# A change to a kernel

A Trainium2 kernel in Tile. Each change is traced through the code before it is run; then its result is given, and at the end why.

## The inputs

From the reference program:

~~~python
D_MODEL = 1024
BATCH = 1
SEQ = 256
DEPTH = 2
CHUNK = 64
Q_BLOCK = 128
N_MIXERS = 2
N_RET_LAYERS = (DEPTH + 1) // 2
N_DIFF_LAYERS = DEPTH // 2
MIX_WIDTH = D_MODEL
MEM_LEN = 256
MEM_HEADS = 4
MEM_HEAD_DIM = 64
MEM_WIDTH = MEM_HEADS * MEM_HEAD_DIM
MAIN_WIDTH = MIX_WIDTH - MEM_WIDTH
RET_HEADS = 6
RET_V_DIM = MAIN_WIDTH // RET_HEADS
RET_QK_DIM = RET_V_DIM // 2
DIFF_HEADS = 6
DIFF_HEAD_DIM = MAIN_WIDTH // (2 * DIFF_HEADS)
DIFF_V_DIM = 2 * DIFF_HEAD_DIM
IN_WIDTH = 3 * MAIN_WIDTH + MEM_WIDTH
FFN_DIM = -(-8 * D_MODEL // (3 * 256)) * 256
EPS = 1e-6
DEPTH_2 = 1
N_MEM = 256
GDN_HEAD_DIM = 128
GDN_WIDTH = D_MODEL
GDN_HEADS = GDN_WIDTH // GDN_HEAD_DIM
CONV_WIDTH = 4
GLA_HEADS = 4
GLA_KEY_WIDTH = D_MODEL // 2
GLA_VAL_WIDTH = D_MODEL
GLA_KEY_DIM = GLA_KEY_WIDTH // GLA_HEADS
GLA_VAL_DIM = GLA_VAL_WIDTH // GLA_HEADS
GLA_GATE_RANK = 16
GLA_GATE_TAU = 16.0
XATTN_HEADS = 4
XATTN_HEAD_DIM = D_MODEL // XATTN_HEADS
D_FF = 4 * D_MODEL
NORM_EPS = 1e-6
def setup_inputs(seed=0):
    out = dict(first_inputs(seed))
    for name, value in second_inputs(seed + 1).items():
        if name != "x":
            out[name + "_2"] = value
    return out
def setup_inputs(seed=0):
    import zlib
    import numpy as np
    out = dict(_drawn_inputs(seed))
    spreads = {}
    factors = {'mem_norm_w': 8.0,
     'mem_q_norm_w': 8.0,
     'mem_k_norm_w': 8.0,
     'ret_gn_w': 3.988,
     'diff_q_norm_w': 5.066,
     'diff_k_norm_w': 5.361,
     'diff_lambda_q2': 8.0,
     'diff_subln_w': 5.332,
     'norm_mix_g_2': 4.913,
     'gdn_norm_g_2': 8.0,
     'gla_b_gate_2': 6.62,
     'gla_norm_g_2': 8.0,
     'norm_xattn_g_2': 8.0,
     'norm_mem_g_2': 8.0,
     'norm_mlp_g_2': 16.616,
     'norm_final_g_2': 8.102}
    for name, (base, spread) in spreads.items():
        noise = np.random.default_rng([zlib.crc32(name.encode()), seed]).standard_normal(out[name].shape)
        drawn = base * np.exp(spread * noise) if base else spread * noise
        out[name] = __import__('jax').numpy.asarray(drawn.astype(out[name].dtype))
    for name, factor in factors.items():
        out[name] = (out[name] * factor).astype(out[name].dtype)
    return out
~~~

## The kernel

This version passes the check below. Parts that the changes do not touch are left out, as marked.

~~~python
import math
from contextlib import ExitStack
import numpy as np
import concourse.bass as bass
import concourse.tile as tile
from concourse import mybir
from concourse._compat import with_exitstack
F32 = mybir.dt.float32
F32R = mybir.dt.float32r
U32 = mybir.dt.uint32
AF = mybir.ActivationFunctionType
ALU = mybir.AluOpType
AX = mybir.AxisListType
PSUM = bass.MemoryType.PSUM
P = 128
D = 1024
S = 256
EPS = 1e-6
BIG = 1e30
FFN = 2816
LAMBDA_INIT = 0.8 - 0.6 * math.exp(-0.3 * 1)
_WEIGHTS = ['w_in', 'w_out', 'w_mem_kv', 'w_gate_up', 'w_down', 'w_in_2', 'w_branch_gdn_2', 'w_branch_gla_2', 'w_out_2',
            'xattn_wq_2', 'xattn_wk_2', 'xattn_wv_2', 'xattn_wo_2', 'mlp_w1_2', 'mlp_w2_2', 'norm_final_g_2']
_OUTS = [((1, 256, 1024), 'float32')]
_COLS = {}
class _Pack:
    def __init__(self):
        self.parts, self.at = [], 0
    def put(self, name, a):
        a = np.ascontiguousarray(a, np.float32).reshape(P, -1)
        _COLS[name] = (self.at, a.shape[1])
        self.at += a.shape[1]
        self.parts.append(a)
def _pack(inputs):
    pk = _Pack()
    put = pk.put
    f = lambda n: np.asarray(inputs[n])
    col = lambda a: a.reshape(-1, P).T
    twice = lambda a: np.concatenate([a, a], -1).T
    every = lambda a: np.broadcast_to(a.reshape(1, -1), (P, a.size))
    i = np.arange(P)
    for name, n in (('attn', 'attn_norm_w'), ('ffn', 'ffn_norm_w'), ('mem', 'mem_norm_w'), ('mem2', 'norm_mem_g_2'),
                    ('mix', 'norm_mix_g_2'), ('xat', 'norm_xattn_g_2'), ('mlp', 'norm_mlp_g_2'), ('ret', 'ret_gn_w'),
                    ('sub', 'diff_subln_w'), ('gdn', 'gdn_norm_g_2'), ('gla', 'gla_norm_g_2'), ('conv', 'gdn_conv_w_2')):
        put(name, col(f(n)))
    for name, n in (('mq', 'mem_q_norm_w'), ('mk', 'mem_k_norm_w'), ('dq', 'diff_q_norm_w'), ('dk', 'diff_k_norm_w')):
        put(name, twice(f(n)))
    put('ident', np.eye(P))
    put('mhalf', np.full((P, 32), -0.5))
    _COLS['_first'] = (0, pk.at)
    put('ones', np.ones((P, P)))
    put('tri', i[:, None] <= i[None, :])
    put('btri', (i[:, None] <= i[None, :]) & (i[:, None] // 64 == i[None, :] // 64))
    put('after', i[:, None] > i[None, :])
    put('blk16', i[:, None] // 16 == np.arange(8)[None, :])
    c = np.arange(64)
    put('lv16', (i[:, None] // 32 == c[None, :] // 16) & (i[:, None] % 32 >= 16))
    s = np.arange(S)
    dist = np.abs(s[:, None] - s[None, :]).astype(np.float32)
    masked = s[None, :] // 64 > s[:, None] // 64
    md = np.where(masked, np.float32(BIG), dist)
    put('md0', md[:P, :P])
    put('md1', md[P:, :])
    put('alog', every(f('gdn_a_log_2')))
    put('dtb', every(f('gdn_dt_bias_2')))
    _COLS['_persist'] = (0, pk.at)
    put('lam', np.concatenate([every(f('diff_lambda_' + n)) for n in ('q1', 'k1', 'q2', 'k2')], 1))
    w = f('w_in_2')[0]
    gw = np.concatenate([w[:, 7184:7200], w[:, 4096:4112]], 1)
    put('gate_w', gw.reshape(8, P, 32).transpose(1, 0, 2))
    put('gate_w2', np.concatenate([f('gla_w_gate2_2')[0], f('gla_b_gate_2'), np.zeros((P - 17, 512), np.float32)], 0))
    lg = np.log(np.float32(1.0) - np.float32(2.0) ** (np.float32(-5.0) - np.arange(6, dtype=np.float32)))
    for h in range(6):
        d = np.where(masked, np.float32(0), np.exp(lg[h] * dist)).astype(np.float32).T
        put(f'dec{h}', np.concatenate([d[:P, :], d[P:, P:]], 1))
    arrays = {'x': f('x')[0]}
    for n in ('mem', 'mem_2'):
        arrays[n] = f(n)[0]
    for n, src in (('xT', 'x'), ('memT', 'mem'), ('mem_2T', 'mem_2')):
        arrays[n] = f(src)[0].T.reshape(8, P, S).transpose(1, 0, 2)
    for n in _WEIGHTS:
        arrays[n] = f(n)
    arrays['small'] = np.concatenate(pk.parts, 1)
    return {n: np.ascontiguousarray(a) for n, a in arrays.items()}
class _Lazy:
    def __init__(self, pair, n):
        self.pair, self.n, self.have = pair, n, []
    def __len__(self):
        return self.n
    def __getitem__(self, k):
        while len(self.have) <= k:
            self.have += self.pair(len(self.have) // 2)
        return self.have[k]
class _Builder:
    def __init__(self, ctx, tc, aps, names, stages):
        self.tc = tc
        self.nc = tc.nc
        self.a = dict(zip(names, aps))
        self.stages = stages
        self.n = self.np = 0
        ent = lambda name, bufs, **k: ctx.enter_context(tc.tile_pool(name=name, bufs=bufs, **k))
        self.cp = ent("const", 1)
        self.sp = ent("stream", 4)
        self.wp = ent("work", 1)
        self.tp = ent("tiny", 1)
        self.dp = ent("scratch", 2, space=bass.MemoryType.DRAM)
        self.pa = ent("acc", 4, space=PSUM)
        self.ps = ent("small", 2, space=PSUM)
        self.lo_count = 0
        self.mT2 = self.xv = self.xT = None
        self.share = 8
        self.units, self.held = 0, {}
        self.use('T', ('sm', 'pg'))
    BUFS = {'T': 14, 'G': 6, 'L': 22, 'H': 8, 'Z': 12, 'B': 4, 'V': 3}
    def t(self, tag='T', dt=F32, shape=(P, 512)):
        self.n += 1
        if tag == 'T':
            tag = self.tag
        return self.wp.tile(list(shape), dt, tag=tag, name=f"{tag}{self.n}", bufs=self.BUFS[tag])
    def big(self):
        return self.t('B', F32, (P, 1024))
    def tiny(self, w=8, tag=None):
        self.n += 1
        big = w > 8
        return self.tp.tile([P, w], F32, tag=f"tiny{tag or self.tag}{big}", name=f"tiny{self.n}", bufs=8 if big else 12 if tag else 28)
    def psum(self, shape=(P, 512)):
        self.n += 1
        self.np += 1
        tag = self.ptags[self.np % len(self.ptags)]
        return self.ps.tile(list(shape), F32, tag=tag, name=f"ps{self.n}", bufs=2)
    def use(self, tag, ptags):
        self.tag, self.ptags = tag, ptags
    def acc(self, shape=(P, 512)):
        self.n += 1
        return self.pa.tile(list(shape), F32, tag="acc", name=f"acc{self.n}")
    def c(self, name):
        o, w = _COLS[name]
        return self.const[:, o:o + w]
    def fetch(self, out, name, last=None):
        o, w = _COLS[name][0], sum(_COLS[last or name]) - _COLS[name][0]
        self.nc.sync.dma_start(out=out, in_=self.a['small'][:, o:o + w])
    def tt(self, out, a, b, op=ALU.mult, eng=None):
        return (eng or self.nc.vector).tensor_tensor(out=out, in0=a, in1=b, op=op)
    def ts(self, out, a, s1, op0=ALU.mult, s2=None, op1=None, eng=None):
        k = {} if op1 is None else {'op1': op1}
        return (eng or self.nc.vector).tensor_scalar(out=out, in0=a, scalar1=s1, scalar2=s2, op0=op0, **k)
    def stt(self, out, a, s, b, op0=ALU.mult, op1=ALU.mult):
        self.nc.vector.scalar_tensor_tensor(out=out, in0=a, scalar=s, in1=b, op0=op0, op1=op1)
    def act(self, out, in_, f, scale=1.0, bias=0.0, **k):
        self.nc.scalar.activation(out, in_, f, scale=scale, bias=bias, **k)
    def rsqrt(self, out, in_):
        n = in_.shape[-1]
        self.nc.gpsimd.tensor_tensor(out=out, in0=in_, in1=self.c('mhalf')[:, :n], op=ALU.pow)
    def later(self, ins, n):
        self.held.setdefault(self.units + n, []).append(ins.ins)
    def mm(self, out, lhsT, rhs, start=True, stop=True):
        self.nc.tensor.matmul(out, lhsT, rhs, start=start, stop=stop, skip_group_check=True)
    def tr(self, out, in_):
        self.nc.tensor.transpose(out, in_, self.ident[:in_.shape[0], :in_.shape[0]])
    def split(self, ps, tag, cols=None):
        hi = self.t(tag, F32R, (P, 2, S))
        lo = self.t(tag, F32R, (P, 2, S))
        if cols is None:
            self.nc.scalar.copy(hi, ps)
            self.tt(lo, ps, hi.bitcast(F32), ALU.subtract)
        else:
            for a in range(2):
                self.act(hi[:, a, :], ps[:, a, :], AF.Copy, scale=cols[a])
                self.stt(lo[:, a, :], ps[:, a, :], cols[a], hi[:, a, :].bitcast(F32), ALU.mult, ALU.subtract)
        return [(hi[:, a, :], lo[:, a, :]) for a in range(2)]
    def transpose_pair(self, srcs):
        ps = self.psum((P, 2, S))
        for a in range(2):
            for t in range(2):
                self.tr(ps[:, a, t * P:(t + 1) * P], srcs[a][t])
        return ps
    def to_T(self, x, n, tag, cols=None):
        out = []
        for p in range(n // 2):
            ps = self.transpose_pair([[x(t, 2 * p + a) for t in range(2)] for a in range(2)])
            out += self.split(ps, tag, None if cols is None else [cols(2 * p + a) for a in range(2)])
        return out
    def stats(self, xs):
        ssq = self.tiny()
        for t in range(2):
            for c in range(2):
                j = self.t('V')
                self.act(j, xs[t][:, c * 512:(c + 1) * 512], AF.Square, accum_out=ssq[:, 2 * t + c:2 * t + c + 1])
        ms = self.tiny(2)
        v = ssq[:, :4].rearrange("p (t c) -> p t c", c=2)
        self.tt(ms, v[:, :, 0], v[:, :, 1], ALU.add)
        self.ts(ms, ms, 1.0 / D, ALU.mult, EPS, ALU.add)
        r = self.tiny(2)
        self.rsqrt(r, ms)
        return ms, r
    def unit(self, w, k0, nk, cols):
        nc = self.nc
        W = sum(b for _, b in cols)
        self.n += 1
        n = self.n
        raw = self.sp.tile([P, 2, 512], F32, tag="raw", name=f"raw{n}", bufs=3)
        parts = [slice(0, 1), slice(1, 2)] if self.units == 0 else [slice(0, nk)]
        for k in parts:
            o = 0
            for c0, wd in cols:
                nc.sync.dma_start(out=raw[:, k, o:o + wd], in_=w[(k0 + k.start) * P:(k0 + k.stop) * P, c0:c0 + wd]
                                  .rearrange("(k p) c -> p k c", p=P))
                o += wd
        hi = self.sp.tile([P, 2, 512], F32R, tag="hi", name=f"hi{n}", bufs=4)
        lo = self.sp.tile([P, 2, 512], F32R, tag="lo", name=f"lo{n}", bufs=4)
        for k in parts:
            nc.scalar.copy(hi[:, k, :W], raw[:, k, :W])
        self.lo_count += 1
        eng = nc.gpsimd if self.lo_count % self.share == 0 else nc.vector
        for k in parts:
            last = self.tt(lo[:, k, :W], raw[:, k, :W], hi[:, k, :W].bitcast(F32), ALU.subtract, eng=eng)
        self.units += 1
        if eng is nc.vector:
            for u in [u for u in self.held if u <= self.units]:
                for i in self.held.pop(u):
                    self.tc.add_manual_dep(i, last.ins.name, mybir.DependencyInfo(
                        mybir.DependencyClass.NoSync, mybir.DependencyReason.DATA), reason="queued behind a split")
        return hi, lo
    def proj(self, hT, w, cols, order=None, meanwhile=None):
        W = sum(b for _, b in cols)
        accs = [self.acc(), self.acc()]
        n = len(hT)
        order = order or list(range(n))
        for i in range(0, n, 2):
            hT[order[i]]
            if i == 2 and meanwhile:
                meanwhile()
            hi, lo = self.unit(w, order[i], 2, cols)
            for t in range(2):
                s = slice(t * P, (t + 1) * P)
                o = accs[t][:, :W]
                for kk in range(2):
                    xh, xl = hT[order[i] + kk]
                    self.mm(o, xh[:, s], hi[:, kk, :W], start=(i + kk == 0), stop=False)
                    self.mm(o, xh[:, s], lo[:, kk, :W], start=False, stop=False)
                    self.mm(o, xl[:, s], hi[:, kk, :W], start=False, stop=(i + kk == n - 1))
        return [a[:, :W] for a in accs]
    def proj_T(self, hT, w, cols):
        W = sum(b for _, b in cols)
        accs = [self.acc((P, 2, S)) for _ in range(W // 256)]
        n = len(hT)
        for k0 in range(0, n, 2):
            hT[k0]
            hi, lo = self.unit(w, k0, 2, cols)
            fk = [(f, kk) for f in range(W // P) for kk in range(2)]
            for f, kk in (sorted(fk, key=lambda v: v[1]) if self.units == 1 else fk):
                s = slice(f * P, (f + 1) * P)
                o = accs[f // 2][:, f % 2, :]
                for _ in range(1):
                    xh, xl = hT[k0 + kk]
                    self.mm(o, hi[:, kk, s], xh, start=(k0 + kk == 0 and f % 2 == 0), stop=False)
                    self.mm(o, hi[:, kk, s], xl, start=False, stop=False)
                    self.mm(o, lo[:, kk, s], xh, start=False, stop=(k0 + kk == n - 1))
        return accs
    def col(self, name, i=0):
        o = _COLS[name][0] + i
        return self.const[:, o:o + 1]
    def setup(self):
        nc, a = self.nc, self.a
        self.x = [self.cp.tile([P, D], F32, name=f"x{t}") for t in range(2)]
        w1, w = _COLS['_first'][1], _COLS['_persist'][1]
        self.const = self.cp.tile([P, w], F32, name="constants")
        self.ident = self.c('ident')
        nc.scalar.dma_start(out=self.const[:, :w1], in_=a['small'][:, :w1])
        self.qkw = self.cp.tile([P, 3], F32, name="qkw")
        nc.vector.memset(self.qkw, 0.0)
        z = self.t('B', F32R, (P, 512))
        nc.vector.memset(z.bitcast(U32), 0)
        for _ in range(8):
            self.mm(self.acc(), z[:, :P], z)
        self.act(self.qkw, self.qkw, AF.Square)
    def setup_rest(self):
        nc, a = self.nc, self.a
        w1, w = _COLS['_first'][1], _COLS['_persist'][1]
        for t in range(2):
            nc.sync.dma_start(out=self.x[t], in_=a['x'][t * P:(t + 1) * P, :])
        nc.sync.dma_start(out=self.const[:, w1:], in_=a['small'][:, w1:w])
        for l in range(2):
            self.stt(self.qkw[:, l:l + 1], self.col('mq', l), 0.125, self.col('mk', l))
        self.stt(self.qkw[:, 2:3], self.col('dq'), 0.125, self.col('dk'))
    def scaled_T(self, src, gname, tag):
        def pair(p):
            raw = self.t('V', F32, (P, 2, S))
            self.nc.sync.dma_start(out=raw, in_=src[:, 2 * p:2 * p + 2, :])
            return self.split(raw, tag, [self.col(gname, 2 * p + a) for a in range(2)])
        return _Lazy(pair, 8)
    def mem_stats(self, ap):
        m = [self.t('B', F32, (P, D)) for _ in range(2)]
        for t in range(2):
            self.nc.sync.dma_start(out=m[t], in_=ap[t * P:(t + 1) * P, :])
        return self.stats(m)
    def head_rms(self, ps, nh, d, epsms):
        sq = self.t('V')
        self.act(sq[:, :nh * d], ps, AF.Square)
        ss = self.tiny(nh, 'N')
        self.nc.vector.tensor_reduce(out=ss, in_=sq[:, :nh * d].rearrange("p (h d) -> p h d", d=d),
                                     op=ALU.add, axis=AX.X)
        self.ts(ss, ss, 1.0 / d, ALU.mult, epsms, ALU.add)
        r = self.tiny(nh, 'N')
        self.rsqrt(r, ss)
        return r
    def bc(self, r, d):
        return r.unsqueeze(2).to_broadcast([P, r.shape[-1], d])
    def h3(self, ap, d):
        return ap.rearrange("p (h d) -> p h d", d=d)
    def mem_kv(self, l):
        accs = self.proj(self.memT, self.a['w_mem_kv'][l], [(0, 512)])
        kn = self.t()
        mv = self.t('L', F32, (P, 2, S))
        ms, rm = self.mem_r
        for t in range(2):
            r = self.head_rms(accs[t][:, :S], 4, 64, ms[:, t:t + 1])
            self.later(self.tt(self.h3(kn[:, t * S:(t + 1) * S], 64), self.h3(accs[t][:, :S], 64), self.bc(r, 64)), (4, 5)[t])
            self.act(mv[:, t, :], accs[t][:, S:], AF.Copy, scale=rm[:, t:t + 1])
        ps = self.transpose_pair([[kn[:, t * S + a * P:t * S + (a + 1) * P] for t in range(2)] for a in range(2)])
        mkT = self.t('L', F32, (P, 2, S))
        self.ts(mkT, ps, self.qkw[:, l:l + 1])
        return mkT, mv
    def mem_setup(self):
        ms, r = self.mem_stats(self.a['mem'])
        e, k = self.cp.tile([P, 2], F32, name="mem_eps"), self.cp.tile([P, 2], F32, name="mem_r")
        self.ts(e, ms, EPS)
        self.nc.vector.tensor_copy(k, r)
        self.mem_r = (e, k)
        self.memT = self.scaled_T(self.a['memT'], 'mem', 'Z')
        self.memT[7]
    def softmax_rows(self, ps, out, z, n=S):
        mx = self.tiny(2)
        self.nc.vector.tensor_reduce(out=mx, in_=ps, op=ALU.max, axis=AX.X)
        self.ts(mx, mx, -1.0)
        for a in range(2):
            self.act(out[:, a, :], ps[:, a, :], AF.Exp, bias=mx[:, a:a + 1], accum_out=z[:, a:a + 1])
    def mem_q(self, qc, epsms):
        qn = self.t('Z')
        for t in range(2):
            r = self.head_rms(qc[t], 4, 64, epsms[:, t:t + 1])
            self.later(self.tt(self.h3(qn[:, t * S:(t + 1) * S], 64), self.h3(qc[t], 64), self.bc(r, 64)), (4, 5)[t])
        return qn
    def mem_attn(self, qn, mkv):
        mkT, mv = mkv
        ps = self.transpose_pair([[qn[:, t * S + a * P:t * S + (a + 1) * P] for t in range(2)] for a in range(2)])
# ... lines 347 to 351 left out
        for t in range(2):
            lgs = [self.psum((P, 2, S)) for _ in range(2)]
            for hp in range(2):
                for b in range(2):
                    s = slice(b * 64, (b + 1) * 64)
                    self.mm(lgs[b][:, hp, :], qT[s, hp, t * P:(t + 1) * P], mkT[s, hp, :])
            for b in range(2):
# ... lines 359 to 377 left out
        ps = self.transpose_pair([[om[:, t * S + a * P:t * S + (a + 1) * P] for t in range(2)] for a in range(2)])
        return self.split(ps, 'L')
    def add_x(self, accs, c, scale=None):
        for t in range(2):
            xs = self.x[t][:, c * 512:(c + 1) * 512]
            if scale is None:
                self.tt(xs, accs[t], xs, ALU.add)
            else:
                self.stt(xs, accs[t], scale if isinstance(scale, float) else scale[:, t:t + 1], xs, ALU.mult, ALU.add)
    def out_proj(self, hT, w, scale=None, order=None, gname=None, off=0):
        self.add_x(self.proj(hT, w, [(0, 512)], order), 0, scale)
        xT = self.x_T2(gname, off) if gname else None
        self.add_x(self.proj(hT, w, [(512, 512)], order, xT and (lambda: xT[3])), 1, scale)
        return xT
    def ret_layer(self):
        nc, w = self.nc, self.a['w_in'][0]
        hT = self.scaled_T(self.a['xT'], 'attn', 'H')
        qk = []
        for cols in ([(0, 512)], [(512, 256)]):
            for ps in self.proj_T(hT, w, cols):
                e = self.t('T', F32, (P, 2, S))
                (nc.scalar.copy if len(qk) % 2 else nc.vector.tensor_copy)(e, ps)
                qk.append(e)
        self.setup_rest()
# ... lines 402 to 404 left out
        self.ts(hr, r, 0.5)
        self.stt(rv, r, 64.0 ** -0.5, r)
        dec = []
        for h in range(6):
# ... lines 409 to 412 left out
        for h in range(6):
            s = slice((h % 2) * 64, (h % 2) * 64 + 64)
            f = h // 2
            q, k = qk[f // 2][s, f % 2, :], qk[(3 + f) // 2][s, (3 + f) % 2, :]
# ... lines 417 to 433 left out
        on = {}
        for t in range(2):
            for hg in range(2):
                o = self.psum()
                for hh in range(3):
                    h = hg * 3 + hh
                    for j in range(t + 1):
                        blk = (0 if t == 0 else (P if j == 0 else S))
                        self.mm(o[:, hh * P:(hh + 1) * P], dT[h][:, blk:blk + P],
                                v[j][h // 4][:, (h % 4) * P:(h % 4 + 1) * P], start=(j == 0), stop=(j == t))
# ... lines 444 to 449 left out
        for c, wd in ((0, 512), (1, 256)):
            g = self.proj(hT, w, [(1536 + c * 512, wd)])
            for t in range(2):
                e = self.t()
                self.act(e[:, :wd], g[t], AF.Tanh, scale=hr[:, t:t + 1])
                self.stt(e[:, :wd], e[:, :wd], 1.0, g[t], ALU.add, ALU.mult)
                sg[t, c] = e
        og = [[None] * 6 for _ in range(2)]
        for t in range(2):
            for hg in range(2):
                e = on[t, hg]
                for lo, hi, c in (((0, 3, 0),) if hg == 0 else ((3, 4, 0), (4, 6, 1))):
                    d = e[:, (lo - 3 * hg) * P:(hi - 3 * hg) * P]
                    base = lo * P - c * 512
                    self.tt(d, d, sg[t, c][:, base:base + (hi - lo) * P])
                for h in range(3):
                    og[t][hg * 3 + h] = e[:, h * P:(h + 1) * P]
        oT = self.to_T(lambda t, f: og[t][f], 6, 'L', lambda f: self.col('ret', f))
        self.mkv1 = self.mem_kv(1)
        self.xT = self.out_proj(oT + omT, self.a['w_out'][0], order=[6, 7, 0, 1, 2, 3, 4, 5], gname='ffn')
    def ffn(self, l):
        nc = self.nc
        hT = self.take('ffn', 8 * l)
        wg, wd = self.a['w_gate_up'][l], self.a['w_down'][l]
        mid = []
        for c in range(11):
            pg, pu = self.proj_T(hT, wg, [(c * 256, 256), (FFN + c * 256, 256)])
            if c == 0:
                _, r = self.stats(self.x)
                R = self.row(r)
            s = self.t('T', F32, (P, 2, S))
            self.tt(s, pg, R)
            self.act(s, s, AF.Silu)
            self.tt(s, pu, s)
            mid += self.split(s, 'Z' if c < (6, 2)[l] else 'L')
        self.xT = self.out_proj(mid, wd, r, **({} if l else {'gname': 'attn', 'off': 8}))
    def take(self, gname, off=0):
        xT, self.xT = self.xT, None
        return xT or self.x_T2(gname, off)
    def row(self, r):
        ps = self.psum()
        for t in range(2):
            d = self.t()
            self.ts(d[:, :P], self.ident, r[:, t:t + 1])
            self.mm(ps[:, t * P:(t + 1) * P], self.c('ones'), d[:, :P])
        self.n += 1
        R = self.cp.tile([P, S], F32, tag="row", name=f"row{self.n}", bufs=1)
        self.nc.vector.tensor_copy(R, ps[:, :S])
        return R.unsqueeze(1).to_broadcast([P, 2, S])
    def x_T2(self, gname, off=0, xs=None):
        xs = xs or self.x
        return _Lazy(lambda p: self.split(
            self.transpose_pair([[xs[t][:, (2 * p + a) * P:(2 * p + a + 1) * P] for t in range(2)] for a in range(2)]),
            'H', [self.col(gname, off + 2 * p + a) for a in range(2)]), 8)
    def diff_layer(self):
        nc, w = self.nc, self.a['w_in'][1]
        hT = self.take('attn', 8)
        a = self.proj(hT, w, [(0, 256), (768, 256)])
        ms, r = self.stats(self.x)
        mT2 = self.mT2 = self.scaled_T(self.a['mem_2T'], 'mem2', 'Z')
        mT2[7]
        epsms = self.tiny(2)
        self.ts(epsms, ms, EPS)
        lam4 = self.t()
        self.fetch(lam4[:, :S], 'lam')
        l4 = lam4[:, :S].rearrange("p (a b d) -> p a b d", b=2, d=64)
        pr = self.t()
        p3 = pr[:, :P].rearrange("p (a d) -> p a d", d=64)
        self.tt(p3, l4[:, :, 0, :], l4[:, :, 1, :])
        ls = self.tiny(2)
        nc.vector.tensor_reduce(out=ls, in_=p3, op=ALU.add, axis=AX.X)
        self.act(ls, ls, AF.Exp)
        nlam = self.tiny(1)
        self.tt(nlam, ls[:, 1:2], ls[:, 0:1], ALU.subtract)
        self.ts(nlam, nlam, -LAMBDA_INIT, ALU.add)
        v = [[None, None] for _ in range(2)]
        aT = {}
        ez = [self.tiny(6) for _ in range(2)]
        def normalized(a):
            nrm = []
            for t in range(2):
                rr = self.head_rms(a[t], 8, 64, epsms[:, t:t + 1])
                e = self.t('Z')
                self.later(self.tt(self.h3(e, 64), self.h3(a[t], 64), self.bc(rr, 64)), (4, 5)[t])
                nrm.append(e)
            return nrm
        def scores(hp, nrm):
            qk = []
            for p in range(2):
# ... lines 539 to 541 left out
                if p == 0:
                    self.ts(e, ps, self.qkw[:, 2:3])
                else:
                    nc.scalar.copy(e, ps)
                qk.append(e)
            for t in range(2):
                n = (t + 1) * P
                md = self.c('md0' if t == 0 else 'md1')
                ps = [self.psum((P, 2, S)) for _ in range(2)]
                for b in range(2):
                    for c in range(2):
                        s = slice(c * 64, c * 64 + 64)
                        self.mm(ps[c][:, b, :n], qk[0][s, b, t * P:(t + 1) * P], qk[1][s, b, :n])
                e = [self.t('T', F32, (P, 2, S)) for _ in range(2)]
                z = [self.tiny(2) for _ in range(2)]
                for c in range(2):
                    for b in range(2):
                        slope = 2.0 ** (-8.0 * (2 * hp + b + 1) / 6)
                        self.stt(e[c][:, b, :n], md, -slope, ps[c][:, b, :n], ALU.mult, ALU.add)
                    self.softmax_rows(e[c][:, :, :n], e[c][:, :, :n], z[c], n)
                f = self.tiny(2)
                self.nc.vector.reciprocal(f, z[1])
                self.stt(f, f, nlam, z[0])
                self.stt(ez[t][:, 2 * hp:2 * hp + 2], z[0], EPS, z[0])
                pt = self.psum((P, 2, 2, P))
                for b in range(2):
                    self.stt(e[0][:, b, :n], e[1][:, b, :n], f[:, b:b + 1], e[0][:, b, :n], ALU.mult, ALU.add)
                    for j in range(t + 1):
                        self.tr(pt[:, b, j, :], e[0][:, b, j * P:(j + 1) * P])
                at = self.t('L', F32, (P, 2, 2, P))
                nc.scalar.copy(at[:, :, :t + 1, :], pt[:, :, :t + 1, :])
                aT[t, hp] = at
        def values(half):
            c = self.proj(hT, w, [(1536 + half * 512, 512)])
            for t in range(2):
                v[t][half] = self.t('G')
                wd = S if half else 512
                self.act(v[t][half][:, :wd], c[t][:, :wd], AF.Copy, scale=r[:, t:t + 1])
            return self.mem_q([c[t][:, S:] for t in range(2)], epsms) if half else None
        def outputs():
            on = {}
            for t in range(2):
                for hg in range(2):
# ... lines 585 to 590 left out
                    sq = self.t()
                    self.act(sq[:, :384], o[:, :384], AF.Square)
                    ss = self.tiny(3)
                    nc.vector.tensor_reduce(out=ss, in_=self.h3(sq[:, :384], P), op=ALU.add, axis=AX.X)
                    self.stt(ss, ss, 1.0 / P, ez[t][:, hg * 3:hg * 3 + 3], ALU.mult, ALU.add)
                    rr = self.tiny(3)
                    self.rsqrt(rr, ss)
# ... lines 598 to 624 left out
        hT = self.x_T2('mix', 0, xn)
# ... lines 626 to 633 left out
        on = []
# ... lines 635 to 677 left out
    def gates(self, hT):
        nc, a = self.nc, self.a
        par = self.const[:, _COLS['alog'][0]:_COLS['alog'][0] + 16]
        raw, sp = self.big(), self.big()
# ... lines 682 to 684 left out
        hi, lo = k8(sp[:, :256].bitcast(F32R)), k8(sp[:, 256:512].bitcast(F32R))
        nc.scalar.copy(hi, k8(raw[:, :256]))
        self.tt(lo, k8(raw[:, :256]), hi.bitcast(F32), ALU.subtract)
        ps = self.psum((P, 2, S))
# ... lines 689 to 699 left out
        g = self.tp.tile([P, 2, 8], F32, name="gdn_g")
        beta = self.tp.tile([P, 2, 8], F32, name="gdn_beta")
# ... lines 702 to 739 left out
        ps = self.psum()
# ... lines 741 to 743 left out
        self.ngc = self.tp.tile([P, 2, 8], F32, name="gdn_ngc")
        self.ts(self.ngc.rearrange("p t h -> p (t h)"), ps[:, :16], -1.0)
        self.kds = self.tp.tile([P, 8], F32, name="gdn_kds")
        self.tt(self.kds, ps[:, 16:24], self.ngc[:, 0, :], ALU.add)
        self.act(self.kds, self.kds, AF.Exp)
        self.egc = self.tp.tile([P, 8], F32, name="gdn_egc")
        self.act(self.egc, ps[:, 8:16], AF.Exp)
        gh, gl = self.tp.tile([P, 2, 8], F32R, name="gdn_gh"), self.tp.tile([P, 2, 8], F32, name="gdn_gl")
# ... lines 752 to 755 left out
        self.after, self.ones = k[:, :P], k[:, P:2 * P]
        nc.vector.tensor_copy(self.after, self.c('after'))
# ... lines 758 to 761 left out
        accs = self.proj_T(hT, w, [(kind * 1024 + g * 512, 512)])
# ... lines 763 to 775 left out
    def decays(self, g):
        E = []
# ... lines 778 to 789 left out
        ps = self.psum()
# ... lines 791 to 795 left out
    def gdn(self, g, z, E, eg1):
        nc = self.nc
        zq, zk, zv = z
        hT = lambda zz, h: zz[h // 2][:, h % 2, :]
# ... lines 800 to 827 left out
        A, LT = [], self.big()
# ... lines 829 to 857 left out
        dr = self.dp.tile([8, 8, 16, 16], F32, tag="dr", name=f"dr{self.n}")
# ... lines 859 to 862 left out
        N = sub[:64, :256].rearrange("p (k i) -> p k i", i=16)
# ... lines 864 to 877 left out
        dr2 = self.dp.tile([8, 8, 2, 16, 16], F32, tag="dr2", name=f"dr2_{self.n}")
        nc.sync.dma_start(out=dr2.rearrange("n q c i j -> (n q) (c i j)"), in_=tu[:64, :])
        cT, cU = self.t(), self.t()
        T, U = self.big(), self.big()
# ... lines 882 to 888 left out
        X = self.big()
# ... lines 890 to 892 left out
        ps = self.psum()
# ... lines 894 to 898 left out
        py, pu = self.psum(), self.psum()
# ... lines 900 to 925 left out
        ps = self.psum()
# ... lines 927 to 930 left out
        ps = self.psum()
# ... lines 932 to 934 left out
        self.act(nw, ps, AF.Copy, scale=-1.0)
        ps = self.psum()
# ... lines 937 to 940 left out
        ps = self.psum()
# ... lines 942 to 946 left out
        on = []
# ... lines 948 to 965 left out
    def gla(self, hT, w):
# ... lines 967 to 979 left out
        ge = self.tp.tile([P, 16], F32, name="gla_ge")
# ... lines 981 to 1013 left out
        mask = self.tp.tile([P, P], U32, name="gla_mask")
# ... lines 1015 to 1033 left out
        on = [[None, None] for _ in range(2)]
        st = {}
        prev = [None] * 2
        for t in range(2):
            for n in ((0,), (1, 2))[t]:
                rows = slice((n % 2) * 64, (n % 2) * 64 + 64)
                for p in range(2):
# ... lines 1041 to 1047 left out
                    else:
                        for b in range(2):
                            c = (2 * p + b) * 4 + n
                            self.stt(e[:, b, :], prev[p][:, b, :], ge[:, c:c + 1], ps[:, b, :], ALU.mult, ALU.add)
                    prev[p] = e
                    st[n + 1, p] = e
            for p in range(2):
                ps = self.psum((P, 2, S))
                for b in range(2):
                    h = 2 * p + b
                    self.mm(ps[:, b, :], A[t][:, h * P:(h + 1) * P], vh(t, h), stop=False)
                    for n in (2 * t, 2 * t + 1):
                        if n:
                            rows = slice((n % 2) * 64, (n % 2) * 64 + 64)
                            self.mm(ps[rows, b, :], qd[p][:, b, n * 64:(n + 1) * 64], st[n, p][:, b, :],
                                    start=False, stop=(n % 2 == 1))
                f = ps.rearrange("p a d -> p (a d)")
                rr = self.head_rms(f, 2, S, 128.0 * EPS)
# ... lines 1066 to 1070 left out
    def xattn_setup(self):
        self.xk = []
        self.mem2_r = self.cp.tile([P, 2], F32, name="mem2_r")
        self.nc.vector.tensor_copy(self.mem2_r, self.mem_stats(self.a['mem_2'])[1])
        self.R2 = self.row(self.mem2_r)
    def xattn_k(self, mT, c):
        for ps in self.proj_T(mT, self.a['xattn_wk_2'][0], [(c * 512, 512)]):
            e = self.t('L', F32, (P, 2, S))
            self.tt(e, ps, self.R2)
            self.xk.append(e)
    def xattn_v(self, mT):
        v = [[None, None] for _ in range(2)]
        for c in range(2):
            for t, ps in enumerate(self.proj(mT, self.a['xattn_wv_2'][0], [(c * 512, 512)])):
                v[t][c] = self.t('L')
                self.act(v[t][c], ps, AF.Copy, scale=self.mem2_r[:, t:t + 1])
        return v
    def xattn(self):
        nc, a = self.nc, self.a
        hT = self.take('xat')
        if self.mT2 is None:
            self.mT2 = self.scaled_T(a['mem_2T'], 'mem2', 'Z')
            self.xattn_setup()
            for c in range(2):
                self.xattn_k(self.mT2, c)
        if self.xv is None:
            self.xv = self.xattn_v(self.mT2)
        k = self.xk
        q = []
        for c in range(2):
            for ps in self.proj_T(hT, a['xattn_wq_2'][0], [(c * 512, 512)]):
                e = self.t('L', F32, (P, 2, S))
                nc.vector.tensor_copy(e, ps)
# ... lines 1104 to 1110 left out
        for t in range(2):
            for hp in range(2):
# ... lines 1113 to 1117 left out
                mx, z = self.tiny(2), self.tiny(2)
                nc.vector.tensor_reduce(out=mx, in_=lg, op=ALU.max, axis=AX.X)
                self.ts(mx, mx, nrs[:, t:t + 1])
                e = self.t('T', F32, (P, 2, S))
                for b in range(2):
                    self.act(e[:, b, :], lg[:, b, :], AF.Exp, scale=rs[:, t:t + 1], bias=mx[:, b:b + 1],
                             accum_out=z[:, b:b + 1])
                nc.vector.reciprocal(z, z)
                for b in range(2):
                    self.ts(e[:, b, :], e[:, b, :], z[:, b:b + 1])
                pn[t, hp] = e
        v = self.xv
        oT = []
        for h in range(4):
            ps = self.transpose_pair([[pn[t, h // 2][:, h % 2, m * P:(m + 1) * P] for t in range(2)]
                                      for m in range(2)])
            e = self.t('T', F32, (P, 2, S))
            (nc.scalar.copy if h % 2 else nc.vector.tensor_copy)(e, ps)
            o = self.psum((P, 2, S))
            for f in range(2):
                c = (2 * h + f) * P
                for m in range(2):
                    self.mm(o[:, f, :], v[m][c // 512][:, c % 512:c % 512 + P], e[:, m, :], start=(m == 0), stop=(m == 1))
            oT += self.split(o, 'Z')
        self.xT = self.out_proj(oT, a['xattn_wo_2'][0], gname='mlp')
    def mlp(self):
        nc, a = self.nc, self.a
        hT = self.take('mlp')
        mid = []
        for c in range(8):
            for p, ps in enumerate(self.proj_T(hT, a['mlp_w1_2'][0], [(c * 512, 512)])):
                tag = 'Z' if c < 3 else 'L'
                m = self.t('T', F32, (P, 2, S))
                self.ts(m, ps, 0.0, ALU.max)
                hi = self.t(tag, F32R, (P, 2, S))
                lo = self.t(tag, F32R, (P, 2, S))
                self.act(hi, m, AF.Square)
                self.tt(m, m, m)
                self.tt(lo, m, hi.bitcast(F32), ALU.subtract)
                mid += [(hi[:, b, :], lo[:, b, :]) for b in range(2)]
        _, r = self.stats(self.x)
        r2 = self.tiny(2)
        self.tt(r2, r, r)
        self.out_proj(mid, a['mlp_w2_2'][0], r2)
    def finish(self):
        nc = self.nc
        g = self.big()
        nc.gpsimd.dma_start(out=g, in_=self.a['norm_final_g_2'].unsqueeze(0).to_broadcast([P, D]))
        half = lambda ap, c: ap[:, c * 512:(c + 1) * 512]
        ssq = [self.tiny(2) for _ in range(2)]
        first = [self.t() for _ in range(2)]
        for c in range(2):
            for t in range(2):
                j = self.t('V')
                self.act(j, half(self.x[t], c), AF.Square, accum_out=ssq[t][:, c:c + 1])
                if c == 0:
                    self.tt(first[t], half(self.x[t], 0), half(g, 0))
        for t in range(2):
            ms, r = self.tiny(1), self.tiny(1)
            self.ts(ssq[t][:, 0:1], ssq[t][:, 0:1], 1.0 / D, ALU.mult, EPS, ALU.add)
            self.ts(ms, ssq[t][:, 1:2], 1.0 / D, ALU.mult, ssq[t][:, 0:1], ALU.add)
            self.rsqrt(r, ms)
            self.act(first[t], first[t], AF.Copy, scale=r)
            self.stt(half(self.x[t], 1), half(self.x[t], 1), r, half(g, 1))
            nc.scalar.dma_start(out=half(self.a['out'][0, t * P:(t + 1) * P, :], 0), in_=first[t])
            nc.sync.dma_start(out=half(self.a['out'][0, t * P:(t + 1) * P, :], 1), in_=half(self.x[t], 1))
    def run(self):
        on = lambda n: self.stages is None or n in self.stages
        self.setup()
        if on('ret'):
            self.ret_layer()
        else:
            self.setup_rest()
            if on('diff'):
                self.mem_setup()
                self.mkv1 = self.mem_kv(1)
        if on('ffn0'):
            self.ffn(0)
        if on('diff'):
            self.diff_layer()
        if on('ffn1'):
            self.ffn(1)
        if on('mix'):
            self.mixer()
        if on('xattn'):
            self.xattn()
        if on('mlp'):
            self.mlp()
        if on('final'):
            self.finish()
        else:
            for t in range(2):
                self.nc.sync.dma_start(out=self.a['out'][0, t * P:(t + 1) * P, :], in_=self.x[t])
@with_exitstack
def kernel_body(ctx: ExitStack, tc: tile.TileContext, names, *aps, stages=None):
    _Builder(ctx, tc, aps, names, stages).run()
def kernel(**inputs):
    import concourse.bacc as _bacc
    from concourse.bass_utils import run_bass_kernel_spmd as _run
    nc = _bacc.Bacc("TRN2", target_bir_lowering=False, num_devices=1)
    arrays, args, names = {}, [], []
    for name, a in _pack(inputs).items():
        names.append(name)
        arrays[f"in_{name}_dram"] = a
        args.append(nc.dram_tensor(f"in_{name}_dram", a.shape, mybir.dt.from_np(a.dtype), kind="ExternalInput").ap())
    for i, (shape, dtype) in enumerate(_OUTS):
        dt = mybir.dt.from_np(np.dtype(dtype))
        names.append('out')
        args.append(nc.dram_tensor(f"out_{i}_dram", shape, dt, kind="ExternalOutput").ap())
    with tile.TileContext(nc) as tc:
        kernel_body(tc, names, *args)
    r = _run(nc, [arrays], core_ids=[0])
    return r.results[0]["out_0_dram"]
~~~

## The check

Each version is built for the chip and then run in the instruction-level simulator with its race detector on. The run must end, and the outputs must be finite and agree with the reference within bounds. A version can fail by a data race, a semaphore race, a deadlock, NaN or inf, wrong values, a read of memory that it has not written, or a refusal by the build. The simulator fills memory that was never written with NaN and refuses most reads of bytes that still belong to an earlier tile. Tile gives a tile its slot at its first write; tiles of one tag take their slots in the order in which the code first writes them, while other ready work may be reordered; a deadlock over slots is found when the kernel is built.

## Change 1, to the kernel above

~~~diff
--- before.py
+++ after.py
@@ -82,6 +82,11 @@
         arrays[n] = f(n)
     arrays['small'] = np.concatenate(pk.parts, 1)
     return {n: np.ascontiguousarray(a) for n, a in arrays.items()}
+class _Halves(tuple):
+    def __new__(cls, hl, both):
+        self = super().__new__(cls, hl)
+        self.both = both
+        return self
 class _Lazy:
     def __init__(self, pair, n):
         self.pair, self.n, self.have = pair, n, []
@@ -109,9 +114,10 @@
         self.lo_count = 0
         self.mT2 = self.xv = self.xT = None
         self.share = 8
+        self.n2 = 0
         self.units, self.held = 0, {}
         self.use('T', ('sm', 'pg'))
-    BUFS = {'T': 14, 'G': 6, 'L': 22, 'H': 8, 'Z': 12, 'B': 4, 'V': 3}
+    BUFS = {'T': 14, 'G': 6, 'L': 22, 'H': 4, 'Z': 12, 'B': 4, 'V': 3}
     def t(self, tag='T', dt=F32, shape=(P, 512)):
         self.n += 1
         if tag == 'T':
@@ -158,8 +164,12 @@
     def tr(self, out, in_):
         self.nc.tensor.transpose(out, in_, self.ident[:in_.shape[0], :in_.shape[0]])
     def split(self, ps, tag, cols=None):
-        hi = self.t(tag, F32R, (P, 2, S))
-        lo = self.t(tag, F32R, (P, 2, S))
+        both = None
+        if tag == 'H':
+            both = self.t(tag, F32R, (P, 2, 2, S))
+            hi, lo = both[:, 0], both[:, 1]
+        else:
+            hi, lo = self.t(tag, F32R, (P, 2, S)), self.t(tag, F32R, (P, 2, S))
         if cols is None:
             self.nc.scalar.copy(hi, ps)
             self.tt(lo, ps, hi.bitcast(F32), ALU.subtract)
@@ -167,7 +177,7 @@
             for a in range(2):
                 self.act(hi[:, a, :], ps[:, a, :], AF.Copy, scale=cols[a])
                 self.stt(lo[:, a, :], ps[:, a, :], cols[a], hi[:, a, :].bitcast(F32), ALU.mult, ALU.subtract)
-        return [(hi[:, a, :], lo[:, a, :]) for a in range(2)]
+        return [_Halves((hi[:, a, :], lo[:, a, :]), None if both is None else both[:, :, a, :]) for a in range(2)]
     def transpose_pair(self, srcs):
         ps = self.psum((P, 2, S))
         for a in range(2):
@@ -257,6 +267,30 @@
                     self.mm(o, hi[:, kk, s], xl, start=False, stop=False)
                     self.mm(o, lo[:, kk, s], xh, start=False, stop=(k0 + kk == n - 1))
         return accs
+    def acc2(self):
+        self.n += 1
+        self.n2 += 1
+        if self.n2 % 3:
+            return self.pa.tile([P, 2, S], F32, tag="acc", name=f"acc{self.n}")
+        return self.ps.tile([P, 2, S], F32, tag="pg", name=f"acc{self.n}", bufs=2)
+    def proj_T2(self, hT, w, cols):
+        W = sum(b for _, b in cols)
+        accs = [self.acc2() for _ in range(W // P)]
+        n = len(hT)
+        for k0 in range(0, n, 2):
+            hT[k0]
+            hi, lo = self.unit(w, k0, 2, cols)
+            for f in range(W // P):
+                s = slice(f * P, (f + 1) * P)
+                for kk in range(2):
+                    x = hT[k0 + kk]
+                    self.mm(accs[f], hi[:, kk, s], x.both, start=(k0 + kk == 0), stop=False)
+                    self.mm(accs[f][:, 0, :], lo[:, kk, s], x[0], start=False, stop=(k0 + kk == n - 1))
+        return accs
+    def halves(self, out, accs):
+        for a in range(2):
+            self.nc.scalar.copy(out[:, a, :], accs[a][:, 1, :])
+            self.tt(out[:, a, :], accs[a][:, 0, :], out[:, a, :], ALU.add)
     def col(self, name, i=0):
         o = _COLS[name][0] + i
         return self.const[:, o:o + 1]
@@ -473,14 +507,17 @@
         wg, wd = self.a['w_gate_up'][l], self.a['w_down'][l]
         mid = []
         for c in range(11):
-            pg, pu = self.proj_T(hT, wg, [(c * 256, 256), (FFN + c * 256, 256)])
+            accs = self.proj_T2(hT, wg, [(c * 256, 256), (FFN + c * 256, 256)])
             if c == 0:
                 _, r = self.stats(self.x)
                 R = self.row(r)
             s = self.t('T', F32, (P, 2, S))
-            self.tt(s, pg, R)
+            self.halves(s, accs[:2])
+            u = self.t('T', F32, (P, 2, S))
+            self.tt(s, s, R)
+            self.halves(u, accs[2:])
             self.act(s, s, AF.Silu)
-            self.tt(s, pu, s)
+            self.tt(s, u, s)
             mid += self.split(s, 'Z' if c < (6, 2)[l] else 'L')
         self.xT = self.out_proj(mid, wd, r, **({} if l else {'gname': 'attn', 'off': 8}))
     def take(self, gname, off=0):
@@ -1145,14 +1182,15 @@
         hT = self.take('mlp')
         mid = []
         for c in range(8):
-            for p, ps in enumerate(self.proj_T(hT, a['mlp_w1_2'][0], [(c * 512, 512)])):
+            accs = self.proj_T2(hT, a['mlp_w1_2'][0], [(c * 512, 512)])
+            for p in range(2):
                 tag = 'Z' if c < 3 else 'L'
                 m = self.t('T', F32, (P, 2, S))
-                self.ts(m, ps, 0.0, ALU.max)
+                self.halves(m, accs[2 * p:2 * p + 2])
+                self.stt(m, m, 0.0, m, ALU.max, ALU.mult)
                 hi = self.t(tag, F32R, (P, 2, S))
                 lo = self.t(tag, F32R, (P, 2, S))
-                self.act(hi, m, AF.Square)
-                self.tt(m, m, m)
+                nc.scalar.copy(hi, m)
                 self.tt(lo, m, hi.bitcast(F32), ALU.subtract)
                 mid += [(hi[:, b, :], lo[:, b, :]) for b in range(2)]
         _, r = self.stats(self.x)
~~~

### Trace

**Step 1. Hunks in order, no judgement.**
- `_Halves`: a tuple subclass that also carries `both`.
- `__init__`: adds the counter `self.n2 = 0`. `BUFS['H']` goes from 8 to 4.
- `split`: for tag `'H'`, one tile (P,2,2,S) holds hi and lo. Other tags keep two tiles. The return wraps the pairs in `_Halves`.
- `acc2`, `proj_T2`, `halves`: PSUM tiles [P,2,S] under tags `acc` (4 buffers) and `pg` (2 buffers). The matmul moves hi and lo of x together over 512 columns.
- `ffn`: four accumulators per chunk, combined by `halves`.
- `mlp`: the same, with relu squared through one `stt`.

**Step 2. `_Halves` and the H tiles.** Unpacking `xh, xl = hT[...]` still sees two elements. An H tile was 2 KiB per partition with 8 slots. It is now 2*2*256*4 = 4096 bytes with 4 slots, so the total stays 16 KiB. Four pairs need four tiles, where they needed eight before. `hi[:, a, :]` of `both[:, 0]` is [P,S], and `both[:, :, a, :]` is [P,2,S] with steps 512 and 1. Both halves are written by `act`/`stt` before use. Whether any left-out line takes an `'H'` tile directly cannot be seen.

**Step 3. Who supplies `.both`?** `proj_T2` reads `x.both`. In `ffn` and `mlp` hT comes from `take`, which returns an `x_T2` list, and that calls `split(..., 'H', ...)`. So `both` is set there. The Z and L lists carry None, and on the printed lines they go only to `proj`/`proj_T`.

**Step 4. Matmul shape and accumulation bits.** The output `accs[f]` is 512 fp32, which is one 2 KiB bank; the Trainium skill gives that as the limit for one matmul. The first trip, k0=0 kk=0, has start=True over the whole bank. It clears the bank's bits and writes both halves. `lo` times `x[0]` then adds to half 0. No second start falls in that bank, so the sum is hi*xh + lo*xh in half 0 and hi*xl in half 1. Half 1 never gets stop=True, but the skill says the last flag has no effect on trn2, and `skip_group_check=True` is passed. This is arithmetically sound.

**Step 5. `halves` and the arithmetic.** `scalar.copy` reads half 1 from PSUM into SBUF. The vector add takes half 0 from PSUM and the SBUF copy, so it has one PSUM tensor input, which is legal. In `ffn`, s = pg*R, then Silu, then times u: the earlier formula. In `mlp`, `max(m,0)*m` is relu squared, hi is its rounded copy and lo the remainder. That agrees too. The two engines may want one bank at once, but the copy feeds the add, so they are ordered.

**Step 6. PSUM slots.** The pools total 4 (`acc`) + 2 (`sm`) + 2 (`pg`) = 8 banks, so space holds. `acc2` chooses by `self.n2 % 3`: a multiple of 3 takes `pg`. Each call makes four tiles, so call number i (from 0) starts with n2 = 4i:
- i=0: n2 = 1,2,3,4; pg once (3).
- i=1: 5,6,7,8; pg once (6).
- i=2: 9,10,11,12; pg twice (9 and 12).
- The pattern repeats with period 3, so every i ≡ 2 mod 3 takes both `pg` slots.

`psum()` also draws from `pg`: `self.ptags` is `('sm', 'pg')` and `self.np` alternates. Can a `psum()` tile be needed inside a `proj_T2` call that holds both?

**Step 7. Where is `psum()` used inside `proj_T2`?** The line `hT[k0]` runs the lazy `pair`, which calls `transpose_pair`, which calls `self.psum((P, 2, S))`. `out_proj` with `gname` forces only `xT[3]`, that is pairs 0 and 1. Pairs 2 and 3 are built at k0=4 and k0=6 of the next consumer's first call. Only first calls matter, since later ones find the list complete.

**Step 8. The three first calls.** `proj_T2` appears only in `ffn` (11 calls each) and `mlp` (8 calls).
- ffn(0): i=0, n2 = 1..4. Only accs[2] sits in `pg`. Pairs 2 and 3 use one `sm` and one `pg` tile, and the second `pg` slot serves. It proceeds.
- ffn(1): i=11, n2 = 45,46,47,48. 45 = 3*15 and 48 = 3*16, so accs[0] and accs[3] are both `pg`.
- mlp: i=22, n2 = 89..92. Only 90 is `pg`.

**Step 9. ffn(1), first chunk, by hand.** At k0=0 the loop over f writes accs[0] (pg slot), accs[1], accs[2] (acc) and accs[3] (pg slot). Both `pg` slots are now taken, and their last matmuls come at k0=6. At k0=4, `hT[4]` allocates a `psum()` tile; at k0=6, `hT[6]` allocates another. No other `psum()` falls between them, since `unit` makes none. With `np` alternating, exactly one of the two is `pg`. Its transposes wait for accs[0] or accs[3] to be released. The release follows `halves`, which reads the finished sums. The sums need the k0=4 or k0=6 matmuls, which read `x.both` from that same transpose. This is a cycle.

**Step 10. Can reordering save it?** The transposes read only x and might be ready early. However, tiles of one tag are first written in code order: accs[0] and accs[3] are written at k0=0, ahead of the transpose tile. The order on `pg` is therefore fixed and no schedule escapes.

Could the left-out tail of `diff_layer` matter? If it hands over no `xT`, `take` builds a fresh lazy list and all four pairs fall inside the call: still a `pg` request. If it passes `gname`, pairs 2 and 3 remain. A changed `ptags` before ffn(1) would alter this; no printed line of that path calls `use` again after `__init__`.

**Step 11. Remaining place: `row(r)` at c==0.** It may request `pg` while accs hold both, but `halves` does not depend on R and can run first. That alone closes without a cycle.

**Step 12. Weighing.** Values, shapes, operands and space trace clean. The finding is the slot cycle on `pg` in the first chunk of ffn(1), certain on every schedule and found when the kernel is built. The forecast is a deadlock, with the residual doubt resting on unseen lines that might change `ptags`.

Verdict before the run: it deadlocks (chance of passing: 5 in 100).

### Result

The version deadlocked.

~~~text
DeadlockException: Deadlock detected!
Tile ps685_4581 (needed by I-4582, InstMatmult from kernel.py::165) is waiting for a slot of tag 'pg' of pool 'small' (bufs=2); all of that tag's slots are held by acc679_4531, acc682_4534.
Tile hi712_4740 (needed by I-4742, InstTensorCopy from kernel.py::222) is waiting for a slot of tag 'hi' of pool 'stream' (bufs=4); all of that tag's slots are held by hi687_4594, hi690_4627, hi710_4694, hi711_4717.
Tile acc709_4690 (needed by I-4710, InstMatmult from kernel.py::163) is waiting for a slot of tag 'acc' of pool 'acc' (bufs=4); all of that tag's slots are held by acc680_4532, acc681_4533, acc706_4687, acc707_4688.
Tile raw723_4827 (needed by I-4828, InstDMACopy from kernel.py::216) is waiting for a slot of tag 'raw' of pool 'stream' (bufs=3); all of that tag's slots are held by raw712_4737, raw713_4760, raw722_4804.
If the tiles on a line above must be live at the same time, raise bufs= for their tag or give some of them another tag.
  line 1265, in kernel: with tile.TileContext(nc) as tc:
~~~

## Trying a fix

Step 9 found this: acc679 and acc682 are accs[0] and accs[3] of ffn(1)'s first call, n2 = 45 and 48, and ps685 is the waiting transpose tile. Restart n2 per phase; otherwise mlp would inherit 44 and repeat it. Other message lines are queued behind this cycle.

~~~diff
--- before.py
+++ after.py
@@ -504,4 +504,5 @@
     def ffn(self, l):
         nc = self.nc
+        self.n2 = 0
         hT = self.take('ffn', 8 * l)
         wg, wd = self.a['w_gate_up'][l], self.a['w_down'][l]
@@ -1180,4 +1181,5 @@
     def mlp(self):
         nc, a = self.nc, self.a
+        self.n2 = 0
         hT = self.take('mlp')
         mid = []
~~~

Each phase now begins with n2 = 1..4, so its first call puts only accs[2] in pg, as ffn(0) did. The other pg slot serves lazy transposes and row. The third call still takes both, but the list is complete by then. Buffer counts and space do not change. The remaining risk is a later fault hidden by this one, such as a left-out user of H, or the simulator's treatment of the half without a stop. Chance of passing: 85 in 100.

The patched version passed the check.

The pass confirms that the `pg` cycle was the only fault the check met, and that the half without a stop is accepted; the patched version was not run on a chip. The patch cures the fault and keeps the six-bank rotation. It gives up only the counter's run across phases. Its safety rests on four accumulators per call and a list completed in the first call. No run tested the `mlp` reset alone.

## Why change 1 failed

The deciding rule, that a tile gets its slot at its first write and that tiles of one tag are first written in code order, is stated with the check. Before the change `proj_T` kept its open sums under `acc` alone, so no sum could hold a slot that a `psum()` tile inside the loop was waiting for.

On a chip. The build stops while the instructions are being ordered, so no program exists and nothing reaches a chip.

The trace in hindsight. The forecast was right, and by the right cause. Steps 6 to 10 decided it, and they hold. The result settles two doubts. Step 10 left open whether `diff_layer` hands over a partly built list: with 679 to 682 for the sums and 683 and 684 for two units, ps685 is the first `psum()` of the call, so pairs 0 and 1 existed already. Step 9 left open which of the two requests is `pg`: it is the one at k0=4. Step 11, on `row` while the sums hold both slots, is neither confirmed nor refuted: the failing build stopped earlier, and in the patched version the first call of `ffn` holds only one `pg` slot.

To carry over. When accumulators that stay open over a loop are moved to a PSUM tag that a helper also draws from, count the tag's slots at each rotation of the counter. Check whether work inside that loop whose result the sums still need, such as a lazy producer's, asks for the same tag before the sums close.
